# A change to a kernel

A Trainium2 kernel in raw Bass. Each change is traced through the code before it is run; then its result is given, and at the end why.

## The inputs

From the reference program:

~~~python
D_MODEL = 1024
BATCH = 1
SEQ = 512
DEPTH = 1
D_RNN = D_MODEL
RNN_BLOCKS = 16
RNN_BLOCK_W = D_RNN // RNN_BLOCKS
CONV_W = 4
LRU_C = 8.0
HEAD_DIM = 64
N_Q_HEADS = D_MODEL // HEAD_DIM
N_KV_HEADS = 4
GQA_GROUP = N_Q_HEADS // N_KV_HEADS
WINDOW = 128
ATTN_BLOCK = WINDOW
ROPE_THETA = 10000.0
Q_W = N_Q_HEADS * HEAD_DIM
KV_W = N_KV_HEADS * HEAD_DIM
D_FF = 4 * D_MODEL
PLE_DIM = 256
NORM_EPS = 1e-6
IN_WIDTHS = [D_RNN, D_RNN, Q_W, KV_W, KV_W, D_MODEL, D_MODEL]
IN_TOTAL = int(sum(IN_WIDTHS))
SPLIT_IDX = [int(v) for v in np.cumsum(IN_WIDTHS)[:-1]]
DEPTH_2 = 2
ROPE_THETA_2 = 500000.0
MAX_POS_OFFSET = 4096
A_HEAD_DIM = 64
A_HEADS = D_MODEL // (2 * A_HEAD_DIM)
A_ROT = A_HEAD_DIM // 4
A_PATTERNS = ((128, 1), (512, 4), (2048, 16))
B_HEADS = D_MODEL // 128
B_Q_LORA = 3 * D_MODEL // 8
B_KV_LORA = D_MODEL // 4
B_NOPE = 64
B_ROPE = 32
B_V = 64
C_HEAD_DIM = 64
C_HEADS = D_MODEL // (2 * C_HEAD_DIM)
C_ROT = C_HEAD_DIM // 4
CONV_WIDTH = 3
Q_BLOCK = 128
def setup_inputs(seed=0):
    out = dict(first_inputs(seed))
    for name, value in second_inputs(seed + 1).items():
        if name != "x":
            out[name + "_2"] = value
    return out
def setup_inputs(seed=0):
    import zlib
    import numpy as np
    out = dict(_drawn_inputs(seed))
    spreads = {}
    factors = {'g_mix': 8.0,
     'conv_b': 3.671,
     'b_rg': 8.0,
     'b_ig': 8.0,
     'q_gain': 8.0,
     'k_gain': 8.0,
     'sinks': 25.058,
     'g_mlp': 3.841,
     'g_ple': 64.0,
     'ab_q_norm_2': 44.296,
     'ab_w_q_up_2': 4.503,
     'ab_kv_norm_2': 64.0,
     'c_subln_2': 26.367,
     'ffn_conv_b_2': 8.0}
    for name, (base, spread) in spreads.items():
        noise = np.random.default_rng([zlib.crc32(name.encode()), seed]).standard_normal(out[name].shape)
        drawn = base * np.exp(spread * noise) if base else spread * noise
        out[name] = __import__('jax').numpy.asarray(drawn.astype(out[name].dtype))
    for name, factor in factors.items():
        out[name] = (out[name] * factor).astype(out[name].dtype)
    return out
~~~

## The kernel

This version passes the check below. Parts that the changes do not touch are left out, as marked.

~~~python
import math
from collections import deque
from contextlib import ExitStack
import numpy as np
import concourse.bass as bass
from concourse import mybir
ALU = mybir.AluOpType
ACT = mybir.ActivationFunctionType
AX = mybir.AxisListType
F32 = mybir.dt.float32
F32R = mybir.dt.float32r
I32 = mybir.dt.int32
P = 128
S = 512
D = 1024
KT = D // P
HD = 64
# ... lines 18 to 22 left out
Q_LORA, KV_LORA = 3 * D // 8, D // 4
QL, KVL = Q_LORA // P, KV_LORA // P
B_HEADS, B_NOPE, B_ROPE, B_V = D // 128, 64, 32, 64
B_DIM = B_NOPE + B_ROPE
C_HEADS = 8
ALPHA = 4 ** 0.25
RMS_EPS, LN_EPS = 1e-6, 1e-5
LRU_C = 8.0
# ... lines 31 to 37 stand in the diff
            ("q_gain", 1), ("k_gain", 1), ("g_mlp", KT), ("g_ple", KT), ("q_norm", QL), ("kv_norm", KVL),
            ("subln", 1), ("ln_mix_g", 2 * KT), ("ln_mix_b", 2 * KT), ("ln_ffn_g", 2 * KT),
            ("ln_ffn_b", 2 * KT), ("ffn_conv_w", 2 * 3 * FT2), ("ffn_conv_b", 2 * FT2),
# ... lines 41 to 46 left out
class Engine:
    def __init__(self, engine, sem):
        self.engine, self.sem, self.count, self.waited, self.last = engine, sem, 0, {}, None
    def wait(self, *tokens):
        for t in tokens:
            if t is None:
                continue
            if isinstance(t, list):
                self.wait(*t)
                continue
            sem, value = t
            key = sem.name
            if self.waited.get(key, 0) < value:
                self.waited[key] = value
                self.engine.wait_ge(sem, value)
    def push(self, fn, after=()):
        self.wait(*after)
        self.last = fn(self.engine)
    def mark(self):
        self.count += 1
        self.last.then_inc(self.sem, 1)
        return (self.sem, self.count)
    def step(self, fn, after=()):
        self.push(fn, after)
        return self.mark()
class Loads:
    def __init__(self, sem):
        self.sem, self.count = sem, 0
    def load(self, eng, out, in_, after=()):
        self.count += 16
        eng.push(lambda e: e.dma_start(out, in_), after)
        eng.last.then_inc(self.sem, 16)
        return (self.sem, self.count)
class Buf:
    def __init__(self, ap):
        self.ap, self.ready, self.free, self.open, self.used = ap, [], [], False, 0
class Pair:
    def __init__(self, hi, lo):
        self.hi, self.lo, self.ready, self.free = hi, lo, [], []
def f32(ap):
    return ap.bitcast(F32)
def program(nc, ctx, dram, n_chunks):
    sb = lambda name, shape, dt=F32: ctx.enter_context(nc.sbuf_tensor(name, shape, dt))
    sem = lambda name: ctx.enter_context(nc.semaphore(name))
    pe, act = Engine(nc.tensor, sem("pe_done")), Engine(nc.scalar, sem("act_done"))
# ... lines 92 to 98 left out
    h_hi, h_lo = sb("h_hi", [P, KT, S], F32R), sb("h_lo", [P, KT, S], F32R)
    m_sb = sb("m_tiles", [P, KT, S])
    t_sb = sb("t_tiles", [P, 8, S])
    qk_hi, qk_lo = sb("qk_hi", [P, 4, S], F32R), sb("qk_lo", [P, 4, S], F32R)
    v_hi, v_lo = sb("v_hi", [P, 2, 4, P], F32R), sb("v_lo", [P, 2, 4, P], F32R)
    pt_hi, pt_lo = sb("pt_hi", [P, 2, S], F32R), sb("pt_lo", [P, 2, S], F32R)
# ... lines 105 to 110 stand in the diff
    small = sb("small", [P, 128])
    psum = [ctx.enter_context(nc.psum_tensor(f"bank{i}", [P, S], F32)) for i in range(8)]
    ACC = 2
    bank = [Buf(b[:, :]) for b in psum]
    x = [Buf(x_sb[:, k, :]) for k in range(KT)]
    a = [Pair(a_hi[:, k, :], a_lo[:, k, :]) for k in range(KT)]
    h = [Pair(h_hi[:, k, :], h_lo[:, k, :]) for k in range(KT)]
    m = [Buf(m_sb[:, k, :]) for k in range(KT)]
    t = [Buf(t_sb[:, k, :]) for k in range(8)]
    qk = [Pair(qk_hi[:, k, :], qk_lo[:, k, :]) for k in range(4)]
# ... lines 121 to 126 stand in the diff
    ld = {}
    def load(name, out, in_, after=(), queue=sp):
        if name not in ld:
# ... lines 130 to 137 left out
    slot_hi = [w_hi[:, s, :] for s in range(SPLIT_SLOTS)]
# ... lines 139 to 143 left out
    idle_slots = deque([*range(SPLIT_SLOTS), EXTRA_B])
    retired = {EXTRA_A}
    slot_of, chunk_loaded, chunk_split = {}, {}, {}
# ... lines 147 to 151 left out
    def split_chunk(c):
        r, s = c % RAW_SLOTS, idle_slots.popleft()
        slot_of[c] = s
        free = [slot_used[s], chunk_loaded[c]]
        if stream["round_on_dve"]:
            rounded = dve.step(lambda e: e.tensor_copy(slot_hi[s], raw[:, r, :]), free)
        else:
            rounded = act.step(lambda e: e.activation(slot_hi[s], raw[:, r, :], ACT.Copy), free)
        rest = pool.step(lambda e: e.tensor_tensor(slot_lo[s], raw[:, r, :], f32(slot_hi[s]), ALU.subtract),
                         free + [rounded])
        chunk_split[c] = [rounded, rest]
        raw_read[r] = [rounded, rest]
        load_chunk(c + RAW_SLOTS)
    for c in range(RAW_SLOTS):
        load_chunk(c)
    got_mats = load("mats", mats[:, :, :], dram["mats"])
    def retire_slots(*slots):
        retired.update(slots)
        for s in slots:
            if s in idle_slots:
                idle_slots.remove(s)
    def return_slots(*slots):
# ... lines 174 to 186 stand in the diff
    def product(out, lhs_hi, lhs_lo, rhs_hi, rhs_lo, start, stop):
        pe.push(lambda e: e.matmul(out, lhs_hi, rhs_hi, start=start, stop=False))
        pe.push(lambda e: e.matmul(out, lhs_hi, rhs_lo, start=False, stop=False))
        pe.push(lambda e: e.matmul(out, lhs_lo, rhs_hi, start=False, stop=stop))
    put_off = []
    def later(tiles, steps):
        put_off.append([tiles, steps])
    def flush():
        while put_off:
            put_off.pop(0)[1]()
    def products(jobs, operand, kts=None):
        kts = list(range(len(operand))) if kts is None else kts
        for _, _, b in jobs:
            assert not b.open
            b.open = True
        for i, kt in enumerate(kts):
            for name, nt, b in jobs:
                hi, lo, ends = weight(name, kt, nt)
                if i == 0:
                    pe.wait(*b.free)
                pe.wait(*operand[i].ready)
                product(b.ap, hi, lo, operand[i].hi, operand[i].lo, i == 0, i == len(kts) - 1)
                if ends is not None:
                    slot_used[ends] = [pe.mark()]
                    if ends not in retired:
                        idle_slots.append(ends)
                last = i == len(kts) - 1
                if last:
                    done = (pe.sem, pe.count) if ends is not None else pe.mark()
                    b.ready, b.open = [done], False
                    use_count[0] += 1
                    b.used = use_count[0]
                if not last or b is not jobs[-1][2]:
                    due = [p for p in put_off if p[0] <= 1]
                    for p in put_off:
                        p[0] -= 1
                    for p in due:
                        put_off.remove(p)
                        p[1]()
                    yield
        for o in operand:
            o.free = [done]
        return done
    def linear(name, nt, operand, b, kts=None):
        return products([(name, nt, b)], operand, kts)
    def outputs(jobs, operand, use, kts=None, together=4):
# ... lines 233 to 235 left out
        for i, (_, _, b) in enumerate(group):
# ... lines 237 to 254 left out
    def ring(name, things):
        ring_at[name] = ring_at.get(name, -1) + 1
        return things[ring_at[name] % len(things)]
    def acc(first, last):
        b = min((b for b in bank[first:last] if not b.open), key=lambda b: b.used)
        use_count[0] += 1
        b.used = use_count[0]
        return b
    wait_vec = [got_vec]
    def split(src, ready, dst, lo_engine, hi_engine=None, rows=slice(0, P)):
        hi_engine = hi_engine or act
        free = list(dst.free)
        if hi_engine is act:
            r = act.step(lambda e: e.activation(dst.hi[rows], src[rows], ACT.Copy), [ready, free])
        else:
            r = dve.step(lambda e: e.tensor_copy(dst.hi[rows], src[rows]), [ready, free])
        q = lo_engine.step(lambda e: e.tensor_tensor(dst.lo[rows], src[rows], f32(dst.hi[rows]), ALU.subtract),
                           [ready, free, r])
# ... lines 273 to 286 stand in the diff
    small_ready = [pool.step(lambda e: e.memset(small[:, 0:1], RMS_EPS)),
                   pool.step(lambda e: e.memset(small[:, 1:2], LN_EPS))]
    class Moments:
        def __init__(self, parts):
            self.parts, self.k = parts, 0
        def add(self, src, ready):
            i = self.k % len(self.parts)
            eng, acc = (dve, pool)[i], self.parts[i]
            if self.k < len(self.parts):
                if eng is dve:
                    done = dve.step(lambda e: e.tensor_copy(acc.ap, src), [ready, acc.ready, acc.free])
                else:
                    done = act.step(lambda e: e.activation(acc.ap, src, ACT.Copy), [ready, acc.ready, acc.free])
            else:
                done = eng.step(lambda e: e.tensor_tensor(acc.ap, acc.ap, src, ALU.add), [ready, acc.ready])
            acc.ready, acc.free = [done], []
            self.k += 1
            return done
        def add_square(self, src, ready, tmp):
            i = self.k % len(self.parts)
            if self.k < len(self.parts):
                acc = self.parts[i]
                sq = act.step(lambda e: e.activation(acc.ap, src, ACT.Square), [ready, acc.ready, acc.free])
                acc.ready, acc.free = [sq], []
                self.k += 1
                return sq
            sq = act.step(lambda e: e.activation(tmp.ap, src, ACT.Square), [ready, tmp.ready, tmp.free])
# ... lines 314 to 328 stand in the diff
            tmp = ring("norm_t", t[0:2])
            g = dve.step(lambda e: e.tensor_scalar(tmp.ap, x[k].ap, col(gain, k), None, ALU.mult),
# ... lines 331 to 341 stand in the diff
        b.free = [add]
        x[n].ready, x[n].free = [add], []
    def layer_norm_x(mom, g, b, layer, dst, filler):
        mom.total(bank[7])
        mu = t[6]
        mean = act.step(lambda e: e.activation(mu.ap, bank[7].ap, ACT.Copy, scale=1.0 / D), [bank[7].ready, mu.ready, mu.free])
        mu.ready, mu.free = [mean], []
        bank[7].free = [mean]
        mom = Moments([t[4], t[5]])
        for k in range(KT):
            eng = pool if k % 3 == 2 else dve
            c = eng.step(lambda e, k=k: e.tensor_tensor(x[k].ap, x[k].ap, mu.ap, ALU.subtract),
                         [mean, x[k].ready, x[k].free])
            mu.free.append(c)
            x[k].ready = [c]
# ... lines 357 to 377 stand in the diff
    sm = lambda i: small[:, 8 + KT * i:8 + KT * (i + 1)]
    lam_abs, lam_e, lam_s, lam_s2, lam_acc, c_lru = (sm(i) for i in range(6))
    w = dve.step(lambda e: e.tensor_scalar(lam_abs, lam, -1.0, None, ALU.mult), [wait_vec])
    w = dve.step(lambda e: e.tensor_tensor(lam_abs, lam_abs, lam, ALU.max), [w])
    w = act.step(lambda e: e.activation(lam_e, lam_abs, ACT.Exp, scale=-1.0), [w])
    w = dve.step(lambda e: e.tensor_scalar(lam_s, lam_e, 2.0, None, ALU.add), [w])
# ... lines 384 to 394 left out
    def recurrent_branch():
# ... lines 396 to 398 left out
        def convolve(n, b, done):
            xr, xc = roles(n)["xr"], roles(n)["xc"]
            e1 = dve.step(lambda e: e.tensor_tensor(xr.ap, b.ap, rstd.ap, ALU.mult), [done, rstd.ready, xr.ready, xr.free])
            b.free = [e1]
            e2 = act.step(lambda e: e.activation(xc.ap, xr.ap, ACT.Identity, bias=col("conv_b", n),
                                                 scale=col("conv_w", 3 * KT + n)), [e1, xc.ready, xc.free, wait_vec])
            for d in (1, 2, 3):
                e2 = dve.step(lambda e: e.scalar_tensor_tensor(
# ... lines 407 to 418 left out
        def recur(n):
# ... lines 420 to 423 left out
            e2 = act.step(lambda e: e.activation(th.ap, r.ap, ACT.Tanh, scale=c_col), [th.ready, th.free])
            wv = r
            e3 = dve.step(lambda e: e.tensor_tensor(wv.ap, av.ap, av.ap, ALU.mult), [e1, e2])
            e3 = dve.step(lambda e: e.scalar_tensor_tensor(wv.ap, wv.ap, 1.0, th.ap, ALU.add, ALU.mult), [e2, e3])
# ... lines 428 to 439 left out
        for n in range(KT + 1):
# ... lines 441 to 446 left out
            if n < KT:
# ... lines 448 to 450 left out
                e1 = dve.step(lambda e: e.tensor_tensor(gl.ap, b.ap, rstd.ap, ALU.mult), [done, gl.ready, gl.free])
# ... lines 452 to 454 left out
        dst.ready = [load(f"rope{i}", dst.ap, dram["rope1"][i])]
# ... lines 456 to 461 left out
    ident_ready = act.step(lambda e: e.activation(ident_r[:, :], ident, ACT.Copy), [got_mats])
    sinks = small[:, 64:64 + N_Q]
    got_sinks = load("sinks", sinks, dram["sinks"])
    neg_sinks_ready = dve.step(lambda e: e.tensor_scalar(sinks, sinks, -1.0, None, ALU.mult), [got_sinks])
    q_gain8 = small[:, 2:3]
    got_gain = dve.step(lambda e: e.tensor_scalar(q_gain8, col("q_gain"), HD ** -0.5, None, ALU.mult), [wait_vec])
# ... lines 468 to 474 stand in the diff
        b.free = [d]
        src.free = [swapped, c]
        cos_t.free, sin_t.free = [c], [d]
        r = dve.step(lambda e: e.tensor_tensor(s1.ap, s1.ap, s0.ap, ALU.add), [c, d])
# ... lines 479 to 485 stand in the diff
        done = pe.mark()
        src.free.append(done)
        seen = b.ap.rearrange("p (t d) -> p t d", t=4)
        prev = [done]
        for k, cols in parts:
            at = slice(k * HD, (k + 1) * HD)
# ... lines 492 to 496 left out
        b.free = prev
    stats_sb = sb("stats_sb", [P, 48])
    stat_at = [0]
    def stat_cols():
        at = stat_at[0]
# ... lines 502 to 516 stand in the diff
            s.ready, s.free = [e1], []
            if kind == "v":
                continue
# ... lines 520 to 534 stand in the diff
        width = P if n == 0 else 2 * P
        rows = slice(par * HD, (par + 1) * HD)
        cols = slice(n * P, (n + 1) * P)
        keys = slice((n + 1) * P - width, (n + 1) * P)
        for jj in range(2):
            b = ring("scores", bank[3:5])
            view = b.ap.rearrange("p (h c) -> p h c", h=2)[:, :, 0:width]
            pe.wait(b.free, key.ready, band_ready, ident_ready)
            for u in range(2):
                q = h[4 * g + 2 * jj + u]
                pe.wait(*q.ready)
# ... lines 546 to 559 left out
            e2 = dve.step(lambda e: e.tensor_tensor(nm, nm, neg_sink, ALU.min), [e1, neg_sinks_ready])
            e3 = dve.step(lambda e: e.tensor_tensor(es, nm, neg_sink, ALU.subtract), [e2])
# ... lines 562 to 566 left out
            e3 = act.step(lambda e: e.activation(es, es, ACT.Exp), [e3])
            e4 = dve.step(lambda e: e.tensor_tensor(z, z, es, ALU.add), [ex, e3])
            e4 = dve.step(lambda e: e.reciprocal(z, z), [e4])
            p_t.ready = [dve.step(lambda e: e.tensor_scalar(pview[:, u, :], pview[:, u, :], z[:, u:u + 1], None, ALU.mult), [e4, ex])
                         for u in range(2)]
            p_t.free = []
            yield
    def window_values(g, n, par):
        width, o = (1 if n == 0 else 2), bank[7]
        probs = [t[2 * par], t[2 * par + 1]]
        for cb in range(width):
            b = ring("probs_t", bank[5:7])
            pe.wait(b.free, got_mats, probs[0].ready, probs[1].ready)
            for j in range(4):
                pv = probs[j // 2].ap.rearrange("p (h c) -> p h c", h=2)[:, j % 2, cb * P:(cb + 1) * P]
                pe.push(lambda e: e.transpose(b.ap[:, j * P:(j + 1) * P], pv, ident))
            done = pe.mark()
            for p_t in probs:
                p_t.free = [done]
            dst = ring("pt", pt)
            b.free = split(b.ap, done, dst, dve)
            yield
            if par == 0 and cb == 0:
                pe.wait(*o.free)
            tt = n + cb - (width - 1)
            pe.wait(dst.ready, vv[par].ready)
# ... lines 593 to 597 left out
        if par == 1:
            oview = o.ap.rearrange("p (j q) -> p j q", j=4)
            cols = slice(n * P, (n + 1) * P)
# ... lines 601 to 607 left out
    def window_attention(g):
        units = [(n, par) for n in range(4) for par in range(2)]
        for i in range(len(units) + 1):
# ... lines 611 to 615 left out
            while going:
                going = False
                for s in (soft, vals):
                    if next(s, "end") != "end":
                        going = True
                        yield
    window_out = [[], []]
# ... lines 623 to 629 stand in the diff
            m[n].ready, m[n].free = [e1], []
            yield
    both_halves = [(0, slice(0, HD)), (1, slice(HD, P))]
    weave((qkv_first(0), 6 * KT))
    flush()
# ... lines 635 to 641 left out
    def gated_attention(n, b, done):
        e1 = dve.step(lambda e: e.tensor_tensor(m[n].ap, m[n].ap, b.ap, ALU.mult), [done, m[n].ready])
        b.free = [e1]
# ... lines 645 to 651 left out
    def gate_a(n, b, done):
        e1 = dve.step(lambda e: e.tensor_tensor(t[n].ap, b.ap, rstd.ap, ALU.mult), [done, t[n].ready, t[n].free])
        b.free = [e1]
        e1 = act.step(lambda e: e.activation(t[n].ap, t[n].ap, ACT.Sigmoid), [e1])
        t[n].ready, t[n].free = [e1], []
    def merge(n, b, done):
        e2 = dve.step(lambda e: e.tensor_tensor(t[n].ap, t[n].ap, b.ap, ALU.mult), [done, t[n].ready])
        b.free = [e2]
        e3 = dve.step(lambda e: e.tensor_tensor(m[n].ap, m[n].ap, t[n].ap, ALU.add), [e2, m[n].ready])
        t[n].ready, t[n].free = [e3], []
# ... lines 662 to 671 stand in the diff
        c1, c2 = 6.28125, float(round((2 * math.pi - 6.28125) * 2 ** 21) / 2 ** 21)
        c3 = 2 * math.pi - c1 - c2
        edge = float(np.nextafter(np.float32(math.pi), np.float32(0)))
# ... lines 675 to 677 left out
        pos.ready, pos.free = [w], []
# ... lines 679 to 689 left out
        n_.ready, n_.free = [w], []
# ... lines 691 to 693 left out
        ang.ready, ang.free = [c], []
        cos_t.ready, sin_t.ready = [c], [s]
        cos_t.free, sin_t.free = [], []
    def load_p(rows):
        for k in range(PLE_KT):
            got = load("p", m[7].ap, rows[k * P:(k + 1) * P, :], [m[7].free, m[7].ready])
            m[7].ready, m[7].free = [got], split(m[7].ap, got, qk[k], pool)
    def squared_relu(j, b, done):
        s = ring("ffn", t[0:4])
        e1 = dve.step(lambda e: e.scalar_tensor_tensor(s.ap, b.ap, 0.0, rstd.ap, ALU.max, ALU.mult),
                      [done, s.ready, s.free, rstd.ready])
        b.free = [e1]
# ... lines 706 to 712 stand in the diff
        def add_down(n, b, done, last=grp == N_GRP - 1):
# ... lines 714 to 719 stand in the diff
    def project_p(layer, n_from, n_to):
        for n in range(n_from, n_to):
            c = acc(0, 6)
            done = yield from linear(f"w_ple_proj{layer}", n, qk[0:2], c)
            e = act.step(lambda e: e.activation(m[n].ap, c.ap, ACT.Copy), [done, m[n].ready, m[n].free])
# ... lines 725 to 727 left out
    def embed(layer, src, dst, scaled):
        def gate(n, b, done):
            g = ring("ple", t[0:2])
            if scaled:
                e1 = dve.step(lambda e: e.tensor_tensor(g.ap, b.ap, rstd.ap, ALU.mult), [done, g.ready, g.free, rstd.ready])
# ... lines 733 to 737 left out
            e2 = dve.step(lambda e: e.tensor_tensor(g.ap, m[n].ap, g.ap, ALU.mult), [m[n].ready, e1])
            m[n].free = [e2]
            e3 = dve.step(lambda e: e.tensor_tensor(x[n].ap, x[n].ap, g.ap, ALU.add), [e2, x[n].ready, x[n].free])
# ... lines 741 to 758 left out
        mt.ready, mt.free = [q], [r]
        mask_ready += [r, q]
    def softmax_map(q, k, rows, probs, mask=False, combine=None):
        waiting = None
        for qt in range(4):
            b = ring("scores", bank[ACC:5])
            pe.wait(b.free, q.ready, k.ready)
            cols = slice(qt * P, (qt + 1) * P)
            product(b.ap, q.hi[rows, cols], q.lo[rows, cols], k.hi[rows], k.lo[rows], True, not mask)
            if mask:
                pe.wait(mask_ready)
# ... lines 770 to 777 left out
            e2 = act.step(lambda e: e.activation(p_t.ap, b.ap, ACT.Exp, bias=nm, accum_out=z), [e1, p_t.ready, p_t.free])
            b.free = [e2]
            p_t.ready, p_t.free = [e2], []
            def normalise(z=z, p_t=p_t, first=probs[qt], e2=e2):
                e3 = dve.step(lambda e: e.reciprocal(z, z), [e2])
# ... lines 783 to 785 left out
                else:
                    e3 = dve.step(lambda e: e.tensor_tensor(z, z, combine[0], ALU.mult), [e3, combine[1]])
# ... lines 788 to 790 left out
            if waiting is not None:
                waiting()
            waiting = normalise
            if qt < 3:
                yield
        waiting()
        yield
    def times_values(probs, v, o, first, last):
        pending = None
        for ct in range(5):
            if ct < 4:
                b = ring("probs_t", bank[5:7])
                pe.wait(b.free, *[p_t.ready for p_t in probs])
                for qt in range(4):
                    pe.push(lambda e, qt=qt, ct=ct: e.transpose(b.ap[:, qt * P:(qt + 1) * P], probs[qt].ap[:, ct * P:(ct + 1) * P], ident))
                done = pe.mark()
                for p_t in probs:
                    p_t.free = [done]
                dst = ring("pt", pt)
                b.free = split(b.ap, done, dst, dve)
            if pending is not None:
                c, src = pending
                if c == 0 and first:
                    pe.wait(*o.free)
                pe.wait(src.ready, v.ready)
# ... lines 816 to 822 left out
        o.free = split(o.ap, o.ready, dst, dve)
    def qkv_of(prefix, n, dst, values, s0, s1):
        banks = {}
        if n == 0:
            banks = {"q": acc(3, 5), "k": acc(3, 5)}
            yield from products([(prefix + kind, n, b) for kind, b in banks.items()], a if prefix == "ab_" else h)
        for kind in ("q", "k", "v"):
# ... lines 830 to 845 left out
    def mixture_softmax(i):
        pair, rows = (i // 2) % 2, slice((i % 2) * HD, (i % 2 + 1) * HD)
# ... lines 848 to 862 left out
    def gain_latent(mom, i, gain, at):
        sq = mom.add_square(m[i].ap, m[i].ready, m[6])
        g = dve.step(lambda e: e.tensor_scalar(m[i].ap, m[i].ap, col(gain, at), None, ALU.mult), [m[i].ready, sq, wait_vec])
        m[i].ready, m[i].free = [g], []
    def half_of(steps, n):
        for _ in range(n):
# ... lines 869 to 877 left out
        scratch.ready, scratch.free = [r], []
        cos_t.free, sin_t.free = [d], [c]
        return r
    kpe, kpe_raw, rstd_kv = a[QL + KVL], m[QL + KVL], m[7]
    def norm_latents():
        r = rotate_rows(kpe_raw, m[6])
        for i in range(QL):
            m[i].free = split(m[i].ap, m[i].ready, a[i], pool if i % 2 else dve)
        kv_mom = Moments([rstd_kv])
        for i in range(QL, QL + KVL):
            gain_latent(kv_mom, i, "kv_norm", i - QL)
# ... lines 889 to 900 stand in the diff
        s = m[0]
        done = yield from linear("ab_q_up", hh, a[0:QL], b)
        e1 = dve.step(lambda e: e.tensor_tensor(s.ap, b.ap, rstd.ap, ALU.mult), [done, s.ready, s.free, rstd.ready])
        b.free = [e1]
        s.ready = [e1]
        r = rotate_rows(s, m[1])
        s.ready, s.free = [r], split(s.ap, r, q_dst, pool, rows=slice(0, B_DIM))
# ... lines 908 to 910 left out
        done = yield from linear("ab_kv_up", hh, a[QL:QL + KVL], b2)
        e1 = dve.step(lambda e: e.tensor_tensor(s2.ap, b2.ap, rstd_kv.ap, ALU.mult), [done, s2.ready, s2.free, rstd_kv.ready])
        rstd_kv.free = [e1]
        b2.free = [e1]
        k_free = list(k_dst.free)
        s2.ready, s2.free = [e1], split(s2.ap, e1, k_dst, pool, rows=slice(0, B_NOPE))
# ... lines 917 to 925 left out
    N_A, N_AB = 8, 8 + B_HEADS
# ... lines 927 to 931 left out
    for slot in range(N_AB + 3):
        part, steps = None, 1
        if slot < N_A:
            if slot % 2 == 0:
                main = qkv_mixture(slot // 2)
            part, steps = (half_of(main, PAIR_STEPS // 2) if slot % 2 == 0 else main), PAIR_STEPS // 2
        elif slot == N_A:
            flush()
            rotary_tables(col("freq_b"), col("sign_b"), cos_t, m[6], rstd)
# ... lines 941 to 946 stand in the diff
            out_jobs, out_steps = first_two("ab_w_out", h)
            part, steps = half_of(out_steps, KT), KT
        else:
            part, steps = out_steps, KT
        soft = slot - 2
        vals = slot - 3
        softmax = None if not 0 <= soft < N_AB else mixture_softmax(soft) if soft < N_A else latent_softmax(soft - N_A)
        values = None if not 0 <= vals < N_AB else mixture_values(vals) if vals < N_A else latent_values(vals - N_A)
        weave((part, steps, 0.5 if slot == N_A + 1 else 0.0), (softmax, 4), (values, 10 if slot == N_AB + 2 else 5))
        if slot % 2 == 1 and slot < N_A:
            later(2, lambda u=slot // 2: head_values(m[6 + u % 2], [(0, slice(0, HD))]))
        if slot % 2 == 0 and 2 <= slot < N_A:
# ... lines 959 to 965 stand in the diff
        if slot == N_A + 1:
            return_slots(EXTRA_A, EXTRA_B)
            slot_used[EXTRA_A] = slot_used[EXTRA_B] = [(pe.sem, pe.count)]
    def project_norm(name, layer, src, dst, p_rows, first):
        mom = Moments([t[0], t[1]])
        load_p(p_rows)
        def add(n, b, done):
            add_to_x(n, b, done, ALPHA)
            x[n].free = [mom.add(x[n].ap, x[n].ready)]
        for _, n, b in first:
            add(n, b, b.ready[0])
        at = len(first)
        outputs([(name, n) for n in range(at, KT)], src, lambda i, b, done: add(at + i, b, done), together=0)
        layer_norm_x(mom, "ln_mix_g", "ln_mix_b", layer, dst, project_p(layer + 1, 0, KT // 2))
    def conv_ffn(layer, src, hidden):
        def hidden_tile(j, ft, b, done_g, up):
            s = ring("ffn", t[2:6])
            taps = [col("ffn_conv_w", (layer * 3 + i) * FT2 + ft) for i in range(3)]
            bias = col("ffn_conv_b", layer * FT2 + ft)
            e1 = act.step(lambda e: e.activation(s.ap, b.ap, ACT.Identity, bias=bias, scale=taps[1]),
                          [done_g, s.ready, s.free, wait_vec])
            e1 = dve.step(lambda e: e.scalar_tensor_tensor(s.ap[:, 1:S], b.ap[:, 0:S - 1], taps[0], s.ap[:, 1:S], ALU.mult, ALU.add), [e1])
            e1 = dve.step(lambda e: e.scalar_tensor_tensor(s.ap[:, 0:S - 1], b.ap[:, 1:S], taps[2], s.ap[:, 0:S - 1], ALU.mult, ALU.add), [e1])
# ... lines 989 to 991 left out
            e2 = dve.step(lambda e: e.tensor_tensor(s.ap, s.ap, c.ap, ALU.mult), [e1, c.ready])
            c.free = [e2]
            s.ready, s.free = [e2], split(s.ap, e2, hidden[j], dve)
        mom = Moments([t[0], t[1]])
        gate, up = f"ffn_gate{layer}", f"ffn_up{layer}"
        for g0 in range(0, FT2, KT):
# ... lines 998 to 1005 left out
            for j in range(at, n_j):
                b, c = acc(0, 6), acc(0, 6)
                done_g = run(linear(gate, g0 + j, src, b))
                def queue_up():
                    run(linear(up, g0 + j, src, c))
                    return c
                hidden_tile(j, g0 + j, b, done_g, queue_up)
            def add_down(n, b, done, first=g0 == 0, last=g0 + n_j == FT2):
                add_to_x(n, b, done, ALPHA if first else 1.0)
                if last:
                    x[n].free = [mom.add(x[n].ap, x[n].ready)]
            outputs([(f"ffn_down{layer}", n) for n in range(KT)], hidden[0:n_j], add_down, list(range(g0, g0 + n_j)))
        layer_norm_x(mom, "ln_ffn_g", "ln_ffn_b", layer, src, project_p(layer + 1, KT // 2, KT))
    project_norm("ab_w_out", 0, h, a, dram["p1"], out_jobs)
    rotary_tables(col("freq_ac"), col("sign_ac"), t[6], m[6], m[7])
    conv_ffn(0, a, h)
    embed(1, a, h, False)
    lam_raw = m[6].ap[:, 0:4 * HD]
# ... lines 1024 to 1033 left out
    subln = small[:, 6:7]
    got_subln = dve.step(lambda e: e.tensor_scalar(subln, col("subln"), 1.0 - LAMBDA_INIT, None, ALU.mult), [wait_vec])
    def qkv_diff(hh):
        yield from qkv_of("c_", hh, qk[2 * (hh % 2):2 * (hh % 2) + 2], m[2], m[3], lambda: rstd)
    def diff_values_split(hh):
        b, s, v = acc(0, ACC), m[2], vv[hh % 2]
        pe.wait(b.free, s.ready)
        for tt in range(4):
            pe.push(lambda e: e.transpose(b.ap[:, tt * P:(tt + 1) * P], s.ap[:, tt * P:(tt + 1) * P], ident))
        done = pe.mark()
        s.free = [done]
        view = Pair(v.hi.rearrange("p t d -> p (t d)"), v.lo.rearrange("p t d -> p (t d)"))
        view.free = v.free
        b.free = split(b.ap, done, view, dve)
        v.ready, v.free = view.ready, []
# ... lines 1049 to 1052 left out
        yield from softmax_map(q, k, slice(HD, P), probs, combine=(neg_lam, got_lam))
    def diff_values(hh):
        yield from times_values(t[4 * (hh % 2):4 * (hh % 2) + 4], vv[hh % 2], bank[7], True, True)
        o, mom = m[4], Moments([m[5]])
        e1 = act.step(lambda e: e.activation(o.ap, bank[7].ap, ACT.Copy), [bank[7].ready, o.ready, o.free])
        o.ready, o.free = [e1], []
# ... lines 1059 to 1072 stand in the diff
            part, steps = qkv_diff(slot), 3 * KT
        elif slot == C_HEADS:
            flush()
            out_jobs, out_steps = first_two("c_w_out", a)
            part, steps = half_of(out_steps, KT), KT
        else:
            part, steps = out_steps, KT
        weave((part, steps),
              (diff_softmax(slot - 1) if 0 <= slot - 1 < C_HEADS else None, 8),
              (diff_values(slot - 2) if 0 <= slot - 2 < C_HEADS else None, 18 if slot == C_HEADS + 1 else 6))
        if slot < C_HEADS:
            later(2, lambda hh=slot: diff_values_split(hh))
# ... lines 1085 to 1090 left out
    sp.wait((stored.sem, stored.count))
# ... lines 1092 to 1186 left out
    n_chunks = -(-n_weight_tiles() // CHUNK_TILES)
# ... lines 1188 to 1206 left out
~~~

## The check

Each version is built for the chip and then run in the instruction-level simulator with its race detector on. The run must end, and the outputs must be finite and agree with the reference within bounds. A version can fail by a data race, a semaphore race, a deadlock, NaN or inf, wrong values, a read of memory that it has not written, or a refusal by the build. The simulator fills memory that was never written with NaN and refuses most reads of bytes that still belong to an earlier tile. The race detector takes semaphore waits and drains, with what follows from them, as order. Queue order serves between TensorE's matmuls and transposes, except in the row-tile case below; on another engine it does not order a compute instruction's write after an earlier compute instruction's read, whatever the distance. It also counts as data races, when nothing orders them, two engines on one PSUM bank and 32-partition quadrant, reads included; two matmuls from different row tiles of one tiling mode into one bank and quadrant; and two Pool instructions in which different Q7 cores both read or both write the same 16 partitions, the cores being counted from each operand's start partition. A wait on an engine's compute instruction covers its earlier compute instructions. Most reads of SBUF or PSUM bytes last written under another tensor's name are refused, padding included.

## Change 1, to the kernel above

~~~diff
--- before.py
+++ after.py
@@ -31,7 +31,7 @@
 LAMBDA_INIT = 0.8 - 0.6 * math.exp(-0.3)
 MASKED = -float(2 ** 99)
 CHUNK_TILES = 8
-FILLER_1 = 3
+FILLER_1, FILLER_2 = 3, 2
 RAW_SLOTS, SPLIT_SLOTS = 3, 3
 EXTRA_A, EXTRA_B = SPLIT_SLOTS, SPLIT_SLOTS + 1
 VEC_COLS = [("g_mix", KT), ("conv_w", 4 * KT), ("conv_b", KT), ("b_rg", KT), ("b_ig", KT), ("lam", KT),
@@ -105,6 +105,7 @@
     mask_hi, mask_lo = sb("mask_hi", [P, 4, S], F32R), sb("mask_lo", [P, 4, S], F32R)
     cos_sb, sin_sb = sb("cos_sb", [P, S]), sb("sin_sb", [P, S])
     rstd_sb = sb("rstd_sb", [P, S])
+    inv_sb = sb("inv_sb", [P, 4, 8])
     vec = sb("vec", [P, N_VEC])
     mats = sb("mats", [P, len(MATS), P])
     ident_r = sb("ident_r", [P, P], F32R)
@@ -121,6 +122,7 @@
     vv = [Pair(v_hi[:, k], v_lo[:, k]) for k in range(2)]
     pt = [Pair(pt_hi[:, k, :], pt_lo[:, k, :]) for k in range(2)]
     cos_t, sin_t, rstd = Buf(cos_sb[:, :]), Buf(sin_sb[:, :]), Buf(rstd_sb[:, :])
+    inv_cols = [Buf(inv_sb[:, i, :]) for i in range(4)]
     ident, ones, ones_head, swap_half, swap_rot = (mats[:, i, :] for i in range(len(MATS)))
     def col(name, i=0):
         return vec[:, VEC_AT[name] + i:VEC_AT[name] + i + 1]
@@ -174,13 +176,16 @@
         for s in slots:
             retired.discard(s)
             idle_slots.append(s)
+    def split_ahead(most=len(slot_hi)):
+        while idle_slots and most and len(chunk_split) < n_chunks:
+            split_chunk(len(chunk_split))
+            most -= 1
     def weight(name, kt, nt):
         i = len(order)
         order.append((name, kt, nt))
         c, j = divmod(i, CHUNK_TILES)
         if j == 0:
-            while idle_slots and len(chunk_split) < n_chunks:
-                split_chunk(len(chunk_split))
+            split_ahead()
             pe.wait(*chunk_split[c])
         s, at = slot_of[c], slice(j * P, (j + 1) * P)
         return slot_hi[s][:, at], slot_lo[s][:, at], (s if j == CHUNK_TILES - 1 else None)
@@ -273,14 +278,6 @@
         dst.ready = [r, q]
         dst.free = []
         return [r, q]
-    def inverse_root(b, ready, out, scale, eps, tmp, rows=P):
-        root = act.step(lambda e: e.activation(tmp.ap[0:rows], b.ap[0:rows], ACT.Sqrt, bias=eps_col(eps)[0:rows], scale=scale),
-                        [ready, tmp.ready, tmp.free, small_ready])
-        b.free = [root]
-        inv = dve.step(lambda e: e.reciprocal(out.ap[0:rows], tmp.ap[0:rows]), [root, out.ready, out.free])
-        tmp.ready, tmp.free = [inv], []
-        out.ready, out.free = [inv], []
-        return inv
     EPS_AT = {RMS_EPS: 0, LN_EPS: 1}
     def eps_col(eps):
         return small[:, EPS_AT[eps]:EPS_AT[eps] + 1]
@@ -314,15 +311,51 @@
             tmp.ready = [sq]
             tmp.free = [self.add(tmp.ap, [sq])]
             return sq
-        def total(self, b, matrix=None):
-            matrix = ones if matrix is None else matrix
+        def total(self, b):
             pe.wait(b.free, got_mats)
             for i, acc in enumerate(self.parts):
-                pe.push(lambda e: e.matmul(b.ap, matrix, acc.ap, start=i == 0, stop=i == len(self.parts) - 1), [acc.ready])
+                pe.push(lambda e: e.matmul(b.ap, ones, acc.ap, start=i == 0, stop=i == len(self.parts) - 1), [acc.ready])
             done = pe.mark()
             for acc in self.parts:
                 acc.free = [done]
             b.ready = [done]
+        def inverse_root(self, b, scale, eps, per_head=False, factor=None):
+            n = 2 if per_head else 1
+            cols = ones_head[:, 0:P:HD] if per_head else ones[:, 0:1]
+            inv = ring("inv", inv_cols)
+            sums = b.ap[:, 0:4 * n]
+            pe.wait(b.free, got_mats, *[acc.ready for acc in self.parts])
+            for tt in range(4):
+                for i, acc in enumerate(self.parts):
+                    pe.push(lambda e: e.matmul(sums[:, tt * n:(tt + 1) * n], acc.ap[:, tt * P:(tt + 1) * P], cols,
+                                               start=i == 0, stop=i == len(self.parts) - 1))
+            done = pe.mark()
+            spread = self.parts[0]
+            for acc in self.parts:
+                acc.free = [done]
+            iv = inv.ap[:, 0:4 * n]
+            w = act.step(lambda e: e.activation(iv, sums, ACT.Sqrt, bias=eps_col(eps), scale=scale), [done, inv.free, small_ready])
+            w = dve.step(lambda e: e.reciprocal(iv, iv), [w])
+            if factor is not None:
+                w = dve.step(lambda e: e.tensor_scalar(iv, iv, factor, None, ALU.mult), [w])
+            w = dve.step(lambda e: e.tensor_copy(spread.ap.rearrange("p (g d) -> p g d", g=4 * n),
+                                                 iv.unsqueeze(2).to_broadcast([P, 4 * n, P // n])), [w, done])
+            inv.free, spread.ready = [w], [w]
+            b.open = True
+            def transpose():
+                pe.wait(w)
+                for tt in range(4):
+                    pe.push(lambda e: e.transpose(b.ap[:, tt * P:(tt + 1) * P], spread.ap[:, tt * P:(tt + 1) * P], ident))
+                b.ready, b.open = [pe.mark()], False
+                spread.free = list(b.ready)
+            return transpose
+    def rstd_from(mom, b, out, scale, eps, factor=None):
+        transpose = mom.inverse_root(b, scale, eps, factor=factor)
+        def end():
+            transpose()
+            w = act.step(lambda e: e.activation(out.ap, b.ap, ACT.Copy), [b.ready, out.ready, out.free])
+            b.free, out.ready, out.free = [w], [w], []
+        return end
     def rms_norm(gain, dst):
         mom = Moments([t[4], t[5]])
         def tile(k):
@@ -331,11 +364,11 @@
                          [x[k].ready, tmp.ready, tmp.free, wait_vec])
             x[k].free.append(g)
             tmp.ready, tmp.free = [g], split(tmp.ap, g, dst[k], dve if k % 2 else pool)
+        def square(k):
             x[k].free.append(mom.add_square(x[k].ap, x[k].ready, ring("norm_s", t[2:4])))
         def finish():
-            mom.total(bank[7])
-            inverse_root(bank[7], bank[7].ready, rstd, 1.0 / D, RMS_EPS, t[6])
-        return tile, finish
+            later(3, rstd_from(mom, bank[7], rstd, 1.0 / D, RMS_EPS))
+        return tile, square, finish
     def add_to_x(n, b, done, x_scale=1.0):
         add = dve.step(lambda e: e.scalar_tensor_tensor(x[n].ap, x[n].ap, x_scale, b.ap, ALU.mult, ALU.add),
                        [x[n].ready, x[n].free, done])
@@ -357,21 +390,30 @@
             x[k].free = [mom.add_square(x[k].ap, c, ring("norm_s", t[2:4]))]
         for _ in range(FILLER_1):
             next(filler, None)
-        mom.total(bank[6])
-        inverse_root(bank[6], bank[6].ready, rstd, 1.0 / D, LN_EPS, t[7])
+        transpose = mom.inverse_root(bank[6], 1.0 / D, LN_EPS)
+        for _ in range(FILLER_2):
+            next(filler, None)
+        transpose()
+        w = act.step(lambda e: e.activation(rstd.ap, bank[6].ap, ACT.Copy), [bank[6].ready, rstd.ready, rstd.free])
+        bank[6].free = [w]
         for k in range(KT):
             eng = pool if k % 3 == 2 else dve
             c = eng.step(lambda e, k=k: e.tensor_tensor(x[k].ap, x[k].ap, rstd.ap, ALU.mult),
-                         [rstd.ready, x[k].ready, x[k].free])
+                         [w, x[k].ready, x[k].free])
             y = act.step(lambda e, k=k: e.activation(x[k].ap, x[k].ap, ACT.Identity,
                                                      bias=col(b, layer * KT + k), scale=col(g, layer * KT + k)),
                          [c, wait_vec])
             x[k].ready = [y]
             x[k].free = split(x[k].ap, y, dst[k], dve if k % 2 else pool, dve)
         run(filler)
-    norm_tile, norm_finish = rms_norm("g_mix", a)
+    norm_tile, norm_square, norm_finish = rms_norm("g_mix", a)
+    split_ahead(1)
     for k in range(KT):
         norm_tile(k)
+        if k == 3:
+            split_ahead(1)
+    for k in range(KT):
+        norm_square(k)
     later(3, norm_finish)
     ATANH_TERMS = 9
     lam = vec[:, VEC_AT["lam"]:VEC_AT["lam"] + KT]
@@ -468,7 +510,7 @@
     zeros_v = [pool.step(lambda e: e.memset(f32(part[:, k, :, :])[:, :, (1 - k) * HD:(2 - k) * HD], 0.0))
                for part in (v_hi, v_lo) for k in range(2)]
     def rotate(src, dst, matrix, s0, s1):
-        b = acc(0, 3)
+        b = acc(0, 2)
         swapped = pe.step(lambda e: e.matmul(b.ap, matrix, src.ap, start=True, stop=True), [b.free, src.ready, got_mats])
         c = pool.step(lambda e: e.tensor_tensor(s0.ap, src.ap, cos_t.ap, ALU.mult), [src.ready, s0.ready, s0.free, cos_t.ready])
         d = dve.step(lambda e: e.tensor_tensor(s1.ap, b.ap, sin_t.ap, ALU.mult), [swapped, s1.ready, s1.free, sin_t.ready])
@@ -479,7 +521,7 @@
         s0.ready, s0.free = [r], []
         s1.ready, s1.free = [r], split(s1.ap, r, dst, pool)
     def head_values(src, parts):
-        b = acc(0, 3)
+        b = acc(0, 2)
         pe.wait(b.free, src.ready, got_mats)
         for tt in range(4):
             pe.push(lambda e: e.transpose(b.ap[:, tt * P:(tt + 1) * P], src.ap[:, tt * P:(tt + 1) * P], ident))
@@ -502,15 +544,17 @@
         stat_at[0] = (at + 4) % 48
         return stats_sb[:, at:at + 4]
     def qkv_first(g):
-        banks = {("k", 0): acc(0, 3), ("q", 0): acc(0, 3)}
-        yield from products([("w_k", g, banks["k", 0]), ("w_q", 4 * g, banks["q", 0])], a)
+        banks = {}
+        if g == 0:
+            banks = {("k", 0): acc(0, 2), ("q", 0): acc(0, 2)}
+            yield from products([("w_k", g, banks["k", 0]), ("w_q", 4 * g, banks["q", 0])], a)
         for kind, j in [("k", 0)] + [("q", j) for j in range(4)] + [("v", 0)]:
             if (kind, j) in banks:
                 b = banks[kind, j]
                 done = b.ready[0]
             else:
-                b = acc(0, 3)
-                done = yield from linear("w_q" if kind == "q" else "w_v", 4 * g + j if kind == "q" else g, a, b)
+                b = acc(0, 2)
+                done = yield from linear("w_" + kind, 4 * g + j if kind == "q" else g, a, b)
             s = ring("qkv", m[0:3]) if kind != "v" else m[7]
             e1 = dve.step(lambda e: e.tensor_tensor(s.ap, b.ap, rstd.ap, ALU.mult), [done, rstd.ready, s.ready, s.free])
             b.free = [e1]
@@ -520,15 +564,17 @@
             mom = Moments([ring("head_sq", m[3:5])])
             mom.add_square(s.ap, e1, None)
             def norm(mom=mom, s=s, kind=kind, j=j):
-                bh = acc(0, 3)
-                mom.total(bh, ones_head)
-                inv = mom.parts[0]
-                e2 = inverse_root(bh, bh.ready, inv, 1.0 / HD, RMS_EPS, m[5])
-                gain = q_gain8 if kind == "q" else col("k_gain")
-                e3 = dve.step(lambda e: e.scalar_tensor_tensor(s.ap, s.ap, gain, inv.ap, ALU.mult, ALU.mult), [e2, got_gain])
-                s.ready, inv.ready, inv.free = [e3], [e3], []
-                later(5 if j == 3 else 8, lambda: rotate(s, qk[g % 2] if kind == "k" else h[4 * g + j], swap_half, m[6], ring("rot1", t[4:6])))
-            later(2 + (kind == "q" and j == 0), norm)
+                bh = bank[2]
+                assert not bh.open
+                transpose = mom.inverse_root(bh, 1.0 / HD, RMS_EPS, per_head=True)
+                def scale():
+                    transpose()
+                    gain = q_gain8 if kind == "q" else col("k_gain")
+                    e3 = dve.step(lambda e: e.scalar_tensor_tensor(s.ap, s.ap, gain, bh.ap, ALU.mult, ALU.mult), [bh.ready, s.ready, got_gain])
+                    s.ready, bh.free = [e3], [e3]
+                later(2, scale)
+                later(4, lambda: rotate(s, qk[g % 2] if kind == "k" else h[4 * g + j], swap_half, m[6], ring("rot1", t[4:6])))
+            later(5 if (kind, j) == ("q", 0) else 2, norm)
             yield
     def window_softmax(g, n, par):
         key = qk[g % 2]
@@ -623,7 +669,7 @@
     WINDOW_STEPS = 16 + 22
     def gate_b_early():
         for n in range(KT):
-            b = acc(0, 3)
+            b = acc(0, 2)
             done = yield from linear("w_gate_b", n, a, b)
             e1 = dve.step(lambda e: e.tensor_tensor(m[n].ap, b.ap, rstd.ap, ALU.mult), [done, m[n].ready, m[n].free])
             b.free = [e1]
@@ -662,10 +708,11 @@
         m[n].ready, m[n].free = [e3], split(m[n].ap, e3, a[n], dve if n % 2 else pool)
     outputs([("w_gate_a", n) for n in range(KT)], a, gate_a, together=0)
     outputs([("w_rnn_proj", n) for n in range(KT)], h, merge, together=0)
-    norm_tile, norm_finish = rms_norm("g_mlp", h)
+    norm_tile, norm_square, norm_finish = rms_norm("g_mlp", h)
     def add_mixed(n, b, done):
         add_to_x(n, b, done)
         norm_tile(n)
+        norm_square(n)
     outputs([("w_out", n) for n in range(KT)], a, add_mixed)
     later(3, norm_finish)
     def rotary_tables(freq, sign, ang, n_, pos):
@@ -706,7 +753,7 @@
         e2 = act.step(lambda e: e.activation(s.ap, s.ap, ACT.Square), [e1])
         s.ready, s.free = [e2], split(s.ap, e2, a[j], dve)
     load_p(dram["p0"])
-    ple_tile, ple_finish = rms_norm("g_ple", h)
+    ple_tile, ple_square, ple_finish = rms_norm("g_ple", h)
     N_GRP = D_FF1 // D
     for grp in range(N_GRP):
         outputs([("w_up", grp * KT + j) for j in range(KT)], h, squared_relu, together=0 if grp else 4)
@@ -714,6 +761,7 @@
             add_to_x(n, b, done)
             if last:
                 ple_tile(n)
+                ple_square(n)
         outputs([("w_down", n) for n in range(KT)], a, add_down, list(range(grp * KT, (grp + 1) * KT)))
         if grp == 1:
             rotary_tables(col("freq_ac"), col("sign_ac"), t[5], t[6], t[7])
@@ -889,12 +937,8 @@
             m[i].free = split(m[i].ap, m[i].ready, a[i], pool if i % 2 else dve)
         kpe_raw.ready, kpe_raw.free = [r], split(kpe_raw.ap, r, kpe, dve, rows=PE_ROWS)
         q_total, kv_total = acc(0, ACC), acc(0, ACC)
-        q_mom.total(q_total)
-        inverse_root(q_total, q_total.ready, rstd, 1.0 / Q_LORA, RMS_EPS, rstd)
-        w = dve.step(lambda e: e.tensor_scalar(rstd.ap, rstd.ap, B_DIM ** -0.5, None, ALU.mult), [rstd.ready])
-        rstd.ready = [w]
-        kv_mom.total(kv_total)
-        inverse_root(kv_total, kv_total.ready, rstd_kv, 1.0 / KV_LORA, RMS_EPS, rstd_kv)
+        return (rstd_from(q_mom, q_total, rstd, 1.0 / Q_LORA, RMS_EPS, factor=B_DIM ** -0.5),
+                rstd_from(kv_mom, kv_total, rstd_kv, 1.0 / KV_LORA, RMS_EPS))
     def qkv_latent(hh):
         q_dst, k_dst = qk[2 * (hh % 2)], qk[2 * (hh % 2) + 1]
         b = acc(0, ACC)
@@ -941,6 +985,9 @@
             q_mom = Moments([rstd])
             part, steps = latents(), LATENT_STEPS
         elif slot < N_A + 1 + B_HEADS:
+            if slot == N_A + 1:
+                for end in latent_ends:
+                    end()
             part, steps = qkv_latent(slot - N_A - 1), 2 * HEAD_STEPS
         elif slot == N_A + 1 + B_HEADS:
             flush()
@@ -959,7 +1006,7 @@
             later(2, lambda u=slot // 2 - 1: head_values(m[6 + u % 2], [(1, slice(HD, P))]))
         if slot == N_A:
             head_values(m[7], [(1, slice(HD, P))])
-            norm_latents()
+            latent_ends = norm_latents()
         if N_A < slot <= N_A + B_HEADS:
             j = slot - N_A - 1
             later(1, lambda j=j: head_values(m[2 + j % 2], [(j % 2, slice(HD, P))]))
@@ -1059,14 +1106,15 @@
         bank[7].free = [e1]
         mom.add_square(o.ap, e1, None)
         def norm():
-            b = ring("probs_t", bank[5:7])
-            mom.total(b)
-            inv = m[5]
-            e2 = inverse_root(b, b.ready, inv, 1.0 / P, LN_EPS, inv)
-            e3 = dve.step(lambda e: e.scalar_tensor_tensor(o.ap, o.ap, subln, inv.ap, ALU.mult, ALU.mult), [e2, got_subln])
-            o.ready, inv.ready, inv.free = [e3], [e3], []
-            o.free = split(o.ap, e3, a[hh], pool)
-        later(3, norm)
+            b = bank[7]
+            transpose = mom.inverse_root(b, 1.0 / P, LN_EPS)
+            def scale():
+                transpose()
+                e3 = dve.step(lambda e: e.scalar_tensor_tensor(o.ap, o.ap, subln, b.ap, ALU.mult, ALU.mult), [b.ready, o.ready, got_subln])
+                o.ready, b.free = [e3], [e3]
+                o.free = split(o.ap, e3, a[hh], pool)
+            later(2, scale)
+        later(2, norm)
         yield
     for slot in range(C_HEADS + 2):
         if slot < C_HEADS:
~~~

### Trace

1. Hunks in order.
   - FILLER_2 = 2, `inv_sb` [P,4,8] (128 bytes per partition) and `inv_cols` are added.
   - `split_ahead(most)` replaces the loop in `weight`.
   - The old `inverse_root` (full-width Sqrt and reciprocal) is removed.
   - `total` loses `matrix`.
   - `Moments.inverse_root` returns `transpose`, and `rstd_from` wraps it.
   - `rms_norm` gains `square`. `layer_norm_x` uses the new form on bank 6.
   - One chunk split moves before the first norm and a second into its tile loop.
   - `rotate`, `head_values`, `qkv_first` and `gate_b_early` narrow to banks 0-1, and head norms use bank 2.
   - Latent norms return two ends, called at slot N_A+1.
   - `diff_values`' norm moves from banks 5-6 to bank 7, with two delayed parts.

2. Are the new operands legal? `sums[:, tt*n:(tt+1)*n]` takes fp32 `acc.ap[:, tt*P:(tt+1)*P]` as stationary operand and `cols` of 1 or 2 columns. The four groups run one after another. The Trainium skill's PSUM page says `first_mm` clears bits, not data, over the bank, so finished columns survive. The spread view has g = 4n and d = P/n: 4×128, or 8×64, both 512. Column tt·128 + head·64 + d becomes partition head·64 + d after the transposes, as the head layout needs. Shapes close.

3. Does `inverse_root` order its own accesses? Sqrt waits `done`; DVE waits Sqrt, then each of its own marks. The spread write waits `[w, done]`, and `transpose` waits the last w, which follows the ACT read of the bank. The `inv` ring is guarded by `inv.free = [w]`. `iv` is written by Sqrt before the reciprocal reads it. Closed by `pe.wait(w)`.

4. Chunk splits: the first call splits chunk 0 and k == 3 splits chunk 1. `weight(0)` then finds `chunk_split[0]`. `split_chunk` itself loads c+3, so later chunks have a load. No wait points back to the norm tiles.

5. Is `rstd` emitted before its first reader? `norm_finish` runs at tick 3 and its end at tick 6. During `squared_relu`, ring t[0:4] leaves the spread t[4] alone. What `roles` uses is not shown, but the transpose is due before the first linear ends.

6. `layer_norm_x` no longer updates `rstd.ready`. Is a later writer unordered? Readers in the loop wait `w`. A later `rstd` write descends from all eight x tiles: through squares and sums in the next layer norm, and through the projections of h for the scratch use in `qkv_diff`. Those paths carry the order.

7. Bank 2 in `qkv_first`, g = 0, ticks from q1's linear: norm_k at 2, its scale at 4, norm_q0 at 5, its scale at 7, norm_q1 at 9. For g > 0: k 2 to 4, q0 12 to 14, q1 16 to 18. `assert not bh.open` holds. The spreads m[3], m[4] are refilled at 7 and 14 (g = 0), after their scales. Banks 0 and 1 are both open only for g == 0, where no rotate is pending.

8. Latents: q_total and kv_total hold banks 0 and 1 open from the end of slot N_A to the start of N_A+1. The printed lines between call no `acc(0, ACC)`, and no product tick falls there. The output shares its buffer with the spread, and `out.free` holds the transposes' mark.

9. Diff norms on bank 7. The norm of head hh is registered after the copy of bank 7 at the end of `diff_values(hh)`, runs 2 ticks later, and its `scale` 2 ticks after that. `times_values(..., bank[7], True, True)` of the next head writes bank 7 from its second step (ct = 1, c = 0). Must all four ticks fall in between? In ordinary slots values have 6 steps against 24 of the main stream: registration near main step 20, next head's second step near main step 4. Both parts fit. Slot C_HEADS starts with `flush()`.

10. Slot 8 to slot 9 is the exception. Slot 8 has main 8 steps and `diff_values(6)` 6 steps. Slot 9 has main 8 and `diff_values(7)` at pace 18, with no flush. `weave` and the yields of `times_values` are left out; the step counts imply pacing by done/steps and about one yield per ct. On that reading head 6 registers at 5/6, with one main step left in slot 8. Main step 1 of slot 9 then runs norm(6). Values steps 1 to 3 (0, 1/18, 2/18) follow before main 2, and 4 and 5 before main 3.

11. So head 7's accumulation in bank 7 goes on while scale(6) is pending. scale(6) runs at main 3's tick: `transpose()` waits only w and writes all 512 columns of bank 7, over head 7's finished output. Is this an unordered access? PE to PE is queue order; e3 sets `o.ready`, and head 7's ACT copy waits `bank[7].ready` and `o.ready`, hence e3. The copy is ordered but takes the reciprocal roots of head 6, not head 7's values. Nothing asserts on `b.open` in `times_values`.

12. A second place in the same slot. Main uses two jobs per kt, so a[7] is needed at main step 7. On step 10's reading head 7 registers after main 3: norm at tick 5, scale at tick 7. Products are emitted before the tick in a step, so job 0 reads a[7] before its new split is emitted, with a stale `ready`. The old `later(3, norm)` landed at tick 6, just in time. The split's e3 waits PE transposes issued after that product, so the write is ordered behind the stale read. The bytes are an older finite a[7].

13. Could it be a race instead? If the pacing puts head 7's first bank 7 write before norm(6), the ACT read of sums stands unordered against further PE writes. Under the plain done/steps order, head 7's pt split goes on ACT after norm(6)'s Sqrt, and the PE wait on it covers that read.

14. Weighing: the earlier hunks hold. The bank 7 overlap between heads 6 and 7 follows from the 18-step pace almost however `weave` breaks ties, and the late a[7] adds to it. The values stay finite and on the most natural pacing ordered, so wrong values are forecast, with a PSUM race the nearest alternative.

Verdict before the run: it gives wrong values (chance of passing: 17 in 100).

### Result

The version failed with a data race.

~~~text
PsumBankConflict: PSUM bank conflict (core 0): Activation READ(bank7) and the earlier PE WRITE(bank7) both use PSUM bank 7, partitions 0-31, and nothing orders them: the earlier instruction is PE instruction #8532 and engine Activation is only synchronized with PE instructions through #8525.
Prior Instruction I-18504 :  PE Matmult out=[dt.float32@bank7_set:[[512, 128], [1, 512]]] in=[dt.float32r@pt_hi_set:[[1024, 128], [1, 512]], dt.float32r@v_lo_set+512:[[1024, 128], [1, 128]]] start_tensor_calc=False stop_tensor_calc=False tile_size=(128, 128) tile_position=(0, 0)  update:S[pe_done]++1
Current Instruction I-18485 : ACT Activation wait:S[pe_done]>=883 out=[dt.float32@inv_sb_set+24:[[32, 128], [1, 4]]] in=[dt.float32@bank7_set:[[512, 128], [1, 4]], dt.float32@small_set+1:[[128, 128], [1, 1]], 0.0078125, 0] func=ActivationFunctionType.Sqrt  update:S[act_done]++1
~~~

## Trying a fix

The ACT read is a head norm's Sqrt: scale 0.0078125 is 1/P, and its input is the first four columns of bank7. The PE write is the third matmul of a `product` in `times_values`, with stationary `v_lo` from an odd head. #8525 is likely the last sum; four transposes and three products then reach #8532.

`inverse_root` leaves `b.free` at the older copy of bank 7, so `pe.wait(*o.free)` misses Sqrt. `b = bank[7]` set this off. Step 13 named such a race but dismissed it.

On step 10's reading, ordering alone would leave step 11's overwritten accumulator. The norm needs the short-lived `probs_t` banks, `b.free` naming Sqrt, and a transpose that waits for whoever used the bank meanwhile. Step 12's late a[7] needs both parts within the old three ticks.

~~~diff
--- before.py
+++ after.py
@@ -336,4 +336,5 @@
             iv = inv.ap[:, 0:4 * n]
             w = act.step(lambda e: e.activation(iv, sums, ACT.Sqrt, bias=eps_col(eps), scale=scale), [done, inv.free, small_ready])
+            b.free = [w]
             w = dve.step(lambda e: e.reciprocal(iv, iv), [w])
             if factor is not None:
@@ -344,5 +345,5 @@
             b.open = True
             def transpose():
-                pe.wait(w)
+                pe.wait(w, b.free)
                 for tt in range(4):
                     pe.push(lambda e: e.transpose(b.ap[:, tt * P:(tt + 1) * P], spread.ap[:, tt * P:(tt + 1) * P], ident))
@@ -1107,5 +1108,5 @@
         mom.add_square(o.ap, e1, None)
         def norm():
-            b = bank[7]
+            b = ring("probs_t", bank[5:7])
             transpose = mom.inverse_root(b, 1.0 / P, LN_EPS)
             def scale():
@@ -1115,5 +1116,5 @@
                 o.free = split(o.ap, e3, a[hh], pool)
             later(2, scale)
-        later(2, norm)
+        later(1, norm)
         yield
     for slot in range(C_HEADS + 2):
~~~

Bank 7 now holds only value sums. A `probs_t` bank may be reused between the norm's two parts, but each use is emitted whole: PE waits `b.free`, and the reader leaves its tokens there. All waits point to earlier steps, so no deadlock is added. The norm at one tick and `scale` two later finish at tick three, as before the change. The remaining risk is wrong values elsewhere in the change, which the race hid, or a left-out user of banks 5 and 6. Chance of passing: 77 in 100.

The patched version passed the check.

The run confirms that the race is gone and the outputs agree with the reference; the patched version was not run on a chip. The patch cures the fault and gives up bank 7 as the norm's home. "Bank 7 now holds only value sums" fits the diff heads alone: `rms_norm` and `layer_norm_x` also sum there. "Step 12's late a[7] needs" guesses at the left-out `weave`; no run tested `later(1, norm)` alone. "Three products" in the try means the three matmuls of one `product`.

## Why change 1 failed

A read of a PSUM bank must be ordered before another engine's next write to that bank and quadrant, by a wait on the read's token or on one that follows from it. Before the change the removed `inverse_root` supplied that with `b.free = [root]`, and the diff norm took its bank and finished with it in one step.

The rule is the check's and the Trainium skill's PSUM page's. A chip could be harmed where the two overlap: that page reports `PSUM_COLLISION` and wrong read data for such a pair.

The trace in hindsight. Steps 9 to 11 found the right bank. Counting calls, 17 precede the diff heads, so ring slot 3 of `inv_sb` fits head 2 or 6; likely head 6 against head 7, as step 10 picked. Step 13 raised the race and closed it wrongly: "head 7's pt split goes on ACT after norm(6)'s Sqrt, and the PE wait on it covers that read". That rests on step 10's order, norm(6) before any values step, taken from a left-out `weave`. The instruction numbers fit a split, the one the product waits for, that was emitted before the Sqrt. Step 10's order, and with it step 14's "on the most natural pacing ordered", is then likely false.

The printed code gave a test without that order. Step 3 followed `w` but did not ask which token makes a later bank 7 writer wait for the Sqrt. A norm landing between two `ct` passes of the next head races unless some other wait of PE covers its Sqrt, because the next product waits for a split emitted before the norm. Wrong values would likely also follow, but the unordered pair is met first.

Step 12's late `a[7]` is not confirmed. Its tick count rests on the same assumed pacing, and the patched version runs the norm a tick earlier, so its pass does not settle that step.

To carry over. When a delayed step takes over a PSUM bank that another generator accumulates in, find the token that makes that generator's next write wait for each read in the bank. An emission order guessed from pacing is no such token.
